# A change to a kernel

A Trainium2 kernel in raw Bass. Each change is traced through the code before it is run; then its result is given, and at the end why.

## The inputs

From the reference program:

~~~python
D_MODEL = 1024
BATCH = 1
SEQ = 512
DEPTH = 1
CTX_LEN = 256
GRID_W = 64
EPS = 1e-6
N_ATTN_HEADS = 8
ATTN_DH = 64
ATTN_DV = 2 * ATTN_DH
ATTN_QK_DIM = N_ATTN_HEADS * 2 * ATTN_DH
ATTN_V_DIM = N_ATTN_HEADS * ATTN_DV
ATTN_SCALE = ATTN_DH ** -0.5
ATTN_QBLOCK = 128
ROPE_THETA = 10000.0
ROPE_AXIS_DIM = ATTN_DH // 2
D_SSD = D_MODEL
SSD_HEADDIM = 64
SSD_HEADS = D_SSD // SSD_HEADDIM
SSD_GROUPS = 4
SSD_HPG = SSD_HEADS // SSD_GROUPS
SSD_STATE = 128
SSD_CONV_W = 3
SSD_CHUNK = 64
XBC_DIM = D_SSD + 2 * SSD_GROUPS * SSD_STATE
IN_SPLITS = (ATTN_QK_DIM, 2 * ATTN_QK_DIM, 2 * ATTN_QK_DIM + ATTN_V_DIM, 2 * ATTN_QK_DIM + ATTN_V_DIM + D_SSD, 2 * ATTN_QK_DIM + ATTN_V_DIM + D_SSD + XBC_DIM, 2 * ATTN_QK_DIM + ATTN_V_DIM + D_SSD + XBC_DIM + 2 * SSD_HEADS)
IN_COLS = IN_SPLITS[-1] + 2 * D_MODEL
N_EXPERTS = 64
EXPERT_FF = 256
SHARED_FF = 256
TOP_K = 8
N_EXPERT_GROUPS = 8
TOPK_GROUPS = 4
ROUTED_SCALE = 2.5
MOE_BLOCK = 128
DEPTH_2 = 2
HEAD_DIM = 64
def setup_inputs(seed=0):
    out = dict(first_inputs(seed))
    for name, value in second_inputs(seed + 1).items():
        if name != "x":
            out[name + "_2"] = value
    return out
def setup_inputs(seed=0):
    import zlib
    import numpy as np
    out = dict(_drawn_inputs(seed))
    spreads = {}
    factors = {'lam_k2': 2.92, 'd_skip': 2.817, 'conv_b_2': 4.95}
    for name, (base, spread) in spreads.items():
        noise = np.random.default_rng([zlib.crc32(name.encode()), seed]).standard_normal(out[name].shape)
        drawn = base * np.exp(spread * noise) if base else spread * noise
        out[name] = jnp.asarray(drawn.astype(out[name].dtype))
    for name, factor in factors.items():
        out[name] = (out[name] * factor).astype(out[name].dtype)
    return out
~~~

## The kernel

This version passes the check below. Parts that the changes do not touch are left out, as marked.

~~~python
import itertools
import numpy as np
import concourse.bass as bass
from concourse import mybir
from contextlib import ExitStack
F32 = mybir.dt.float32
ACT = mybir.ActivationFunctionType
ALU = mybir.AluOpType
AX = mybir.AxisListType.X
P = 128
D = 1024
KD = D // P
SEQ = 512
NT = SEQ // P
CTX = 256
NC = CTX // P
EPS = 1e-6
GW = 512
SLOTS = 2
F32R = mybir.dt.float32r
RAW_SLOTS, PART = 4, 2048
# ... lines 22 to 27 stand in the diff
        self.sem, self.n = sem, 0
    def __call__(self, eng, ins):
        self.n += 1
        ins.then_inc(self.sem, 1)
        eng.wait_ge(self.sem, self.n)
class Ring:
    def __init__(self, buf, landed, used):
# ... lines 35 to 39 left out
class Chip:
    def __init__(self, nc, ctx, t):
# ... lines 42 to 45 left out
        self.ps = ctx.enter_context(nc.psum_tensor("banks", [P, 8, GW], F32))
# ... lines 47 to 56 left out
        self.ring = Ring(self.sb(ctx, "weights", [P, SLOTS, KD * GW]),
                         [self.sem(f"weights_landed{i}") for i in range(SLOTS)], self.sem("weights_used"))
        self.gate = self.sb(ctx, "gate_rows", [P, 2, D])
        self.split = SplitRing(self)
# ... lines 61 to 66 left out
    def sb(self, ctx, name, shape, dt=F32, lined=True):
        if lined and shape[0] == P and int(np.prod(shape[1:])) >= 2 * P:
            self.line_up(ctx)
        self.uid += 1
        start = (self.nc.sbuf_base + 31) // 32 * 32
        tensor = ctx.enter_context(self.nc.sbuf_tensor(f"{name}_{self.uid}", shape, dt))
        self.placed[id(tensor)] = (tensor, name, start, shape)
        return tensor
    def rounded(self, tensor):
        _, name, start, shape = self.placed[id(tensor)]
        self.uid += 1
        return self.nc.alloc_sbuf_tensor_at(f"{name}_r_{self.uid}", shape, F32R, offset=start)
    def over(self, tensor, name, shape, dt, skip=0):
# ... lines 80 to 84 left out
    def sem(self, name):
        self.uid += 1
        s = self.nc.alloc_semaphore(f"{name}_{self.uid}")
        self.sems.append(s)
        return s
# ... lines 90 to 136 left out
        self.kept, self.settled, self.lent = None, False, None
# ... lines 138 to 150 left out
        self.lent = self.highs % 2
# ... lines 152 to 187 left out
    def high(self, c, act):
        if self.high_made:
            self.high_made = False
            return
        n = self.highs
        self.highs += 1
        act.wait_ge(self.landed[n % RAW_SLOTS], self.fill[n])
        if n in self.borrowed:
            act.wait_ge(self.used, self.borrowed[n][1])
        elif n - 2 in self.borrowed:
            act.wait_ge(self.used, n - 3)
        elif n >= 2:
            act.wait_ge(self.used, n - 1)
        z = self.sizes[n]
        c.nc.scalar.activation(self.pair(n)[0][:, 0:z], self.raw[n % RAW_SLOTS][:, 0:z], ACT.Copy).then_inc(self.high_ready, 1)
# ... lines 203 to 210 left out
        high, low = self.pair(n)
# ... lines 212 to 221 left out
def split_stage(c, pairs):
    nc = c.nc
    with ExitStack() as s:
        rounded = c.sem("values_rounded")
        block = s.enter_context(nc.Block())
        @block.scalar
        def _(act):
            for high, _, values in pairs:
                nc.scalar.activation(high, values, ACT.Copy).then_inc(rounded, 1)
        @block.vector
        def _(dve):
            for n, (high, low, values) in enumerate(pairs):
                dve.wait_ge(rounded, n + 1)
# ... lines 235 to 241 left out
        c.split.owed = 0
    c.nc.tensor.matmul(out, lhs[0], rhs[1], start=False, stop=False)
    return c.nc.tensor.matmul(out, lhs[1], rhs[0], start=False, stop=stop)
def warm(c, bank, n):
    for _ in range(n):
        c.nc.tensor.matmul(c.ps[:, bank, 0:P], c.ident[:], c.ident[:], start=True, stop=True)
# ... lines 248 to 314 left out
DH = 64
# ... lines 316 to 318 left out
def dilated_attention(c, triples, pair, tiles):
    nc = c.nc
    J = len(triples)
    with ExitStack() as s:
# ... lines 323 to 382 left out
        def _(act):
            for i in range(J + 4):
                if i < J:
                    act.wait_ge(biased, i + 1)
                    nc.scalar.activation(pr[:, i % 3], pr[:, i % 3], ACT.Exp, bias=nm[:, i % 3:i % 3 + 1],
                                         scale=DH ** -0.5, accum_out=total[:, i % 3:i % 3 + 1]).then_inc(expd, 1)
# ... lines 389 to 427 left out
def project_heads(c, jobs, src, ahead=None, given=None, spare=(), scratch=None, pool_work=None, beside=None, tables=None, late=None, first=None, begun=None, opened=None):
    nc = c.nc
    ready = len(begun.pairs) if begun else 0
# ... lines 431 to 434 left out
    with ExitStack() as s:
# ... lines 436 to 510 left out
        def _(act):
# ... lines 512 to 515 left out
            for i, (job, w) in enumerate(works):
# ... lines 517 to 521 left out
                if w["rope"]:
                    if r >= 2:
                        act.wait_ge(roped, r - 1)
                    nc.scalar.activation(raw[:, r % 2, 0:n], bank, ACT.Copy, scale=w.get("scale", 1.0)).then_inc(rawed, 1)
                    r += 1
                else:
                    if w.get("shape"):
                        bank = w["shape"](bank)
                    nc.scalar.activation(w["out"], bank, ACT.Copy, scale=w.get("scale", 1.0)).then_inc(left, 1)
# ... lines 531 to 533 left out
        def _(dve):
# ... lines 535 to 552 left out
            for i, (job, w) in enumerate(works):
# ... lines 554 to 557 left out
                if w["rope"]:
# ... lines 559 to 562 left out
                    nc.vector.scalar_tensor_tensor(raw_low[:, 0:n], c.ps[0:w["m"], i % 4, 0:n], w.get("scale", 1.0), raw[:, r % 2, 0:n].bitcast(F32), ALU.mult, ALU.subtract).then_inc(lowed, 1)
# ... lines 564 to 571 left out
class Rows:
# ... lines 573 to 577 left out
    def square(self, c, act, t, junk):
        c.nc.scalar.activation(junk, c.x[:, t], ACT.Square, scale=1.0 / 32, accum_out=self.mean[:, t:t + 1]).then_inc(self.squared, 1)
# ... lines 580 to 585 left out
class Turn:
    def __init__(self, c, row, xg, rs, rooted, banks, high, low):
        self.row, self.xg, self.rs, self.rooted, self.banks, self.high, self.low = row, xg, rs, rooted, banks, high, low
        self.weighted, self.turned = c.sem("turn_weighted"), c.sem("turn_turned")
        self.highs, self.lows = c.sem("turn_high"), c.sem("turn_low")
    def weigh(self, c, dve, t):
# ... lines 592 to 595 left out
        c.nc.vector.scalar_tensor_tensor(self.xg[:, t % 2], c.x[:, t], self.rs[:, t:t + 1], self.row, ALU.mult, ALU.mult).then_inc(self.weighted, 1)
    def turn(self, c, pe, t, settle=False):
        pe.wait_ge(self.weighted, t + 1)
# ... lines 599 to 647 left out
        self.c, self.res, self.rows, self.turn = c, res, rows, turn
    def act(self, act):
        c, res, rows, turn = self.c, self.res, self.rows, self.turn
# ... lines 651 to 667 left out
        c, res, rows = self.c, self.res, self.rows
# ... lines 669 to 709 left out
        c, res, rows, turn = self.c, self.res, self.rows, self.turn
# ... lines 711 to 726 left out
        c, res, rows = self.c, self.res, self.rows
# ... lines 728 to 762 left out
class TurnPlain(Turn):
    def weigh(self, c, dve, t):
# ... lines 765 to 767 left out
        c.nc.vector.tensor_scalar(self.xg[:, t % 2], c.x[:, t], self.rs[:, t:t + 1], None, ALU.mult).then_inc(self.weighted, 1)
    def block(self, c, k, t):
        return c.hT[:, k, t * P:(t + 1) * P], c.ps[:, self.banks(t, k // 4), (k % 4) * P:(k % 4 + 1) * P]
    def out_v(self, c, dve, t):
        dve.wait_ge(self.turned, 2 * t + 1)
        for k in range(4):
            to, frm = self.block(c, k, t)
            c.nc.vector.tensor_scalar(to, frm, c.scale2[:, k:k + 1], c.shift2[:, k:k + 1], ALU.mult, ALU.add)
    def out_a(self, c, act, t):
        act.wait_ge(self.turned, 2 * t + 2)
        for k in range(4, KD):
            to, frm = self.block(c, k, t)
# ... lines 780 to 782 left out
        c, res, rows, turn = self.c, self.res, self.rows, self.turn
# ... lines 784 to 812 left out
def final_product(c, pe, res, place, n):
    weights = []
# ... lines 815 to 818 left out
        high, low = weights[hf]
# ... lines 820 to 829 left out
def project_norm(c, w, groups, lhs, gain, scratch, rows_of, ahead, begun, rows_late=None):
# ... lines 831 to 833 left out
        rows, turn = rows_of(s, scratch[1])
# ... lines 835 to 872 left out
def ffn(c, l, big, src, gain, next_rows, ahead, early, store, opened, following):
    nc, t = c.nc, c.t
    w_up, w_down = t["w_up_2"][l], t["w_down_2"][l]
    with ExitStack() as s:
        gT = big.rearrange("p (k n) -> p k n", n=SEQ)
        ready = len(opened.pairs)
# ... lines 879 to 883 left out
        conv, bias = columns[:, 0:3], columns[:, 3]
# ... lines 885 to 904 left out
        own, first, second = (own_high, own_low), (src[0][:, 0:4], src[0][:, 4:8]), (src[1][:, 0:4], src[1][:, 4:8])
# ... lines 906 to 957 left out
        def _(act):
# ... lines 959 to 967 left out
            for f in range(KF + 1):
# ... lines 969 to 972 left out
                if f < KF:
                    for v in range(2):
# ... lines 975 to 978 left out
                        nc.scalar.activation(a[:, f % 2, v], c.ps[:, 2 * (f % 4) + v], ACT.Identity, scale=conv[:, 2, ch:ch + 1],
                                             bias=bias[:, ch:ch + 1]).then_inc(begun, 1)
# ... lines 981 to 1069 left out
class ForgetBeside:
    def __init__(self, c, s, fx, t, lf):
# ... lines 1072 to 1076 left out
        self.ready, self.summed, self.parted = c.sem("forget_ready"), c.sem("forget_summed"), c.sem("forget_parted")
    def sp(self, sp):
# ... lines 1079 to 1082 left out
        sp.dma_start(self.bf[:], t["b_f_2"].unsqueeze(0).to_broadcast([P, B_HEADS])).then_inc(self.landed, 16)
        sp.dma_start(fx.pick[:], t["pick"]).then_inc(self.landed, 16)
    def pe(self, pe, i, left):
# ... lines 1086 to 1091 left out
        if i == 5:
            pe.wait_ge(self.ready, 5)
# ... lines 1094 to 1098 left out
    def act(self, act, i):
        c, fx = self.c, self.fx
        if i == 3:
            act.wait_ge(self.ready, 1)
            c.nc.scalar.activation(fx.e, fx.e, ACT.Exp, scale=-1.0).then_inc(self.ready, 1)
            act.wait_ge(self.ready, 2)
            c.nc.scalar.activation(fx.e, fx.e, ACT.Ln, bias=1.0).then_inc(self.ready, 1)
# ... lines 1106 to 1108 left out
    def dve(self, dve, i, left):
        c, fx, lf = self.c, self.fx, self.lf
        if i == 2:
# ... lines 1112 to 1116 left out
            c.nc.vector.scalar_tensor_tensor(fx.e, fx.z, -1.0, fx.z, ALU.mult, ALU.max).then_inc(self.ready, 1)
        if i == 4:
            dve.wait_ge(self.ready, 3)
            for n in (0, 2):
                c.nc.vector.scalar_tensor_tensor(lf[:, :, n * B_HEADS:(n + 1) * B_HEADS], fx.z, 0.0, fx.e, ALU.min, ALU.subtract).then_inc(self.ready, 1)
# ... lines 1122 to 1163 left out
def fox(c, t, room):
# ... lines 1165 to 1169 left out
    own = slice(0, DH), slice(DH, P)
# ... lines 1171 to 1281 left out
def block2(c, out, y_dram, acc):
    nc, t = c.nc, c.t
    gains = t["norm_gains_2"]
    def row(sp, dst, src, landed):
        sp.dma_start(dst, src.to_broadcast([P, D])).then_inc(landed, 16)
# ... lines 1287 to 1290 left out
    with ExitStack() as s2:
        kept = [c.over(acc, f"weight_part{i}", [P, PART], F32R, i * PART) for i in range(2)]
        kept += [c.sb(s2, f"weight_part{i}", [P, PART], F32R) for i in range(2, 4)]
        c.split.kept = kept if c.split.highs % 2 else kept[2:4] + kept[0:2]
        rows = c.sb(s2, "norm_rows", [P, 2, D])
# ... lines 1296 to 1316 left out
        with ExitStack() as s:
            plain = c.sb(s, "oT_parts", [P, 2, KA, SEQ])
            rounded = c.rounded(plain)
# ... lines 1320 to 1322 left out
            with ExitStack() as sa:
# ... lines 1324 to 1354 left out
                for cc in range(4):
                    own = slice(cc * P, (cc + 1) * P)
# ... lines 1357 to 1437 left out
        c.split.kept = None
# ... lines 1439 to 1486 left out
SSD_H, SSD_G, SSD_P = 16, 4, 64
# ... lines 1488 to 1530 left out
def front(c, h, hc, low, lowc, lam, cond, subln, ssd_gain, yT, xt, btok, bT, cT, taps, bias, loads, conv_first):
    nc, t = c.nc, c.t
    flat = lambda a: a[:].rearrange("p a b -> p (a b)")
    with ExitStack() as s:
# ... lines 1535 to 1556 left out
        silud = c.sem("cond_silu")
# ... lines 1558 to 1561 left out
        done, rowed, columned, ready = c.sem("ada_done"), c.sem("ada_rows"), c.sem("ada_columns"), c.sem("ada_ready")
# ... lines 1563 to 1569 left out
        def place(i, z):
            to, tile = dst[i]
            return to[:, 4 * z:4 * z + 4, tile * P:(tile + 1) * P]
        @block.sync
        def _(sp):
# ... lines 1575 to 1587 left out
            sp.dma_start(lv, t["lambdas"].unsqueeze(0).to_broadcast([P, 4, 64])).then_inc(lambda_in, 16)
# ... lines 1589 to 1593 left out
        def _(pe):
# ... lines 1595 to 1611 left out
            def columns_of(i):
                pe.wait_ge(rowed, i + 1)
                if i >= 2:
                    pe.wait_ge(ready, i - 1)
# ... lines 1616 to 1618 left out
            pe.wait_ge(silud, 1)
# ... lines 1620 to 1636 left out
        def _(act):
            def square(i):
                if i:
                    act.wait_ge(summed, i)
                nc.scalar.activation(sq, src[i], ACT.Square, scale=1.0 / 32, accum_out=ss[:, i:i + 1]).then_inc(summed, 1)
# ... lines 1642 to 1644 left out
            def high(k):
                m = mcol[k // 4][:, :, k % 4]
                nc.scalar.activation(h[0][:, k], low[:, k], ACT.Identity, scale=m[:, 0, 0:1], bias=m[:, 1, 0:1]).then_inc(highs, 1)
                nc.scalar.activation(hc[0][:, k], lowc[:, k], ACT.Identity, scale=m[:, 0, 1:2], bias=m[:, 1, 1:2]).then_inc(highs, 1)
            act.wait_ge(columns_in, 16)
            nc.scalar.activation(cond[:], columns[:, COND:COND + 16].rearrange("p (k w) -> p k w", w=2), ACT.Silu).then_inc(silud, 1)
# ... lines 1651 to 1662 left out
            act.wait_ge(ready, 2)
# ... lines 1664 to 1668 left out
            act.wait_ge(ready, 4)
# ... lines 1670 to 1680 left out
        def _(dve):
            L = lambda ins: c.vlink(dve, ins)
            def scale(i):
# ... lines 1684 to 1695 left out
            def column(i):
                kind, half = 1 - i % 2, i // 2
                m = mcol[half][:, i % 2]
                at = ADA_B + 8 * kind + 4 * half
                dve.wait_ge(columned, i + 1)
                b = columns[:, at:at + 4].unsqueeze(2).to_broadcast([P, 4, 2])
                ps = c.ps[:, 2 + i % 2, 0:8].rearrange("p (k w) -> p k w", w=2)
                if kind:
                    g = columns[:, PRE_MIX + 4 * half:PRE_MIX + 4 * half + 4].unsqueeze(2).to_broadcast([P, 4, 2])
                    L(nc.vector.tensor_tensor(m, ps, b, ALU.add))
                    nc.vector.scalar_tensor_tensor(m, m, 1.0, g, ALU.add, ALU.mult).then_inc(ready, 1)
                else:
                    nc.vector.tensor_tensor(m, ps, b, ALU.add).then_inc(ready, 1)
# ... lines 1709 to 1749 left out
            dve.wait_ge(ready, 2)
# ... lines 1751 to 1762 left out
            dve.wait_ge(ready, 4)
# ... lines 1764 to 1768 left out
def ssd(c, s0, w_in, h, hc, xt, yT, drow, first):
    nc, t = c.nc, c.t
    HG = SSD_H // SSD_G
    GP = HG * SSD_P
    bT = c.sb(s0, "B_T", [P, SSD_G, CTX + SEQ])
    cT = c.sb(s0, "C_T", [P, SSD_G, SEQ])
    dt = c.sb(s0, "dt", [P, TC, 2 * SSD_H])
    da = c.sb(s0, "dt_a", [P, TC, 2 * SSD_H])
    tri = c.sb(s0, "triangles", [P, 5, P])
    LE, GT, GE, LT, ONES = range(5)
    ex = c.sb(s0, "decays", [P, TC, 6 * SSD_H])
# ... lines 1780 to 1783 left out
    column = lambda n: plan_of_rows[:, P + n:P + n + 1]
    IS_LOW, MOVES, STAYS, OWN, ONE = 0, 1, 5, 9, 11
# ... lines 1786 to 1789 left out
    def z_step(pe, g, tile, k):
        if g not in z_weights:
            z_weights[g] = [a.rearrange("p (k n) -> p k n", n=GP) for a in c.split.take(pe)]
        at = (g * NT + tile) * GP
        return mm3(c, early_z[:, at:at + GP], [a[:, k, tile * P:(tile + 1) * P] for a in h], [a[:, k] for a in z_weights[g]], k == 0, k == KD - 1)
    with ExitStack() as s:
        btok = c.sb(s, "B_tokens", [P, TC, SSD_G * P], lined=False)
        with ExitStack() as b:
            taps = c.sb(b, "taps", [P, 3, 16])
            bias = c.sb(b, "conv_bias", [P, 16])
            arow = c.sb(b, "a_row", [P, 2 * SSD_H])
            dbias = c.sb(b, "dt_bias", [P, 2 * SSD_H])
            spare = c.rounded(hs[1])
            c.split.kept = [spare[:, n] for n in range(NT)]
            def loads(sp, landed):
                sp.dma_start(arow[:], t["a_log"].rearrange("a d h -> a (d h)").to_broadcast([P, 2 * SSD_H])).then_inc(landed, 16)
                sp.dma_start(dbias[:], t["dt_bias"].rearrange("a d h -> a (d h)").to_broadcast([P, 2 * SSD_H])).then_inc(landed, 16)
                sp.dma_start(tri[:], t["tri"].rearrange("a p n -> p a n")).then_inc(landed, 16)
                sp.dma_start(drow[:], t["d_skip"].to_broadcast([P, SSD_H])).then_inc(landed, 16)
                sp.dma_start(plan_of_rows[:], t["exponent"]).then_inc(landed, 16)
                return 5
            first(btok, bT, cT, taps, bias, loads, conv_tiles(w_in))
            conv_project(c, w_in, h, hc, xt, bT, cT, btok, taps, bias, yT[:].rearrange("p k n -> p (k n)"))
            xparts = c.rounded(c.x)[:].rearrange("p t d -> p (t d)")
            exponents = xparts[:, PART:2 * PART].rearrange("p (t h n) -> p t h n", t=NT, h=HG)
            building_r = xparts[:, PART:PART + SEQ]
            building = building_r.bitcast(F32)
            sums = bT[0:96, :, 0:P]
# ... lines 1818 to 1823 stand in the diff
                c.split.buffers(c, bb)
                first_z = c.split.highs + 1
                in_place = [c.rounded(c.ring.buf)[:].rearrange("p s n -> p (s n)")[:, n * PART:(n + 1) * PART] for n in range(RAW_SLOTS)]
                high_rooms = [xparts[:, 0:PART], c.rounded(c.gate)[:].rearrange("p t d -> p (t d)")]
                for n in range(SSD_G):
                    at = first_z + n
# ... lines 1830 to 1841 left out
                def _(pe):
                    w = c.split.take(pe)
                    for bank, parts, n in ((3, hc, CTX), (2, h, SEQ)):
                        for k in range(KD):
                            last = mm3(c, c.ps[0:2 * SSD_H, bank, 0:n], [a[:, k * 32:(k + 1) * 32] for a in w], [a[:, k] for a in parts], k == 0, k == KD - 1)
# ... lines 1847 to 1854 left out
                    for half in range(2):
                        out = c.ps[:, 1 + half, 0:18 * SSD_H].rearrange("p (t n) -> p t n", t=3)
# ... lines 1857 to 1870 left out
                def _(act):
# ... lines 1872 to 1875 left out
                    for n, (bank, a, z1) in enumerate(((3, 0, CTX), (2, CTX, CTX + SEQ))):
                        act.wait_ge(across, n + 1)
                        nc.scalar.activation(raw[:, a:z1], c.ps[0:2 * SSD_H, bank, 0:z1 - a], ACT.Copy).then_inc(rawed, 1)
                    act.wait_ge(step, 2)
                    nc.scalar.activation(dt[:], dt[:], ACT.Exp, scale=-1.0).then_inc(step, 1)
                    act.wait_ge(step, 3)
                    nc.scalar.activation(dt[:], dt[:], ACT.Ln, bias=1.0).then_inc(step, 1)
                    act.wait_ge(step, 6)
                    nc.scalar.activation(z[:], z[:], ACT.Ln).then_inc(step, 1)
                    for n in range(2):
                        act.wait_ge(summed, n + 1)
                        nc.scalar.activation(ex[:, 3 * n:3 * n + 3], c.ps[:, 1 + n, 0:18 * SSD_H], ACT.Exp)
# ... lines 1888 to 1890 left out
                def _(dve):
# ... lines 1892 to 1896 left out
                    c.vlink(dve, nc.vector.tensor_tensor(z[:], c.ps[:, 0, 0:TC * 32].rearrange("p (t h) -> p t h", h=32),
                                                         dbias[:].unsqueeze(1).to_broadcast([P, TC, 32]), ALU.add))
# ... lines 1899 to 1902 left out
                    nc.vector.tensor_tensor(da[:], dt[:], arow[:].unsqueeze(1).to_broadcast([P, TC, 32]), ALU.mult).then_inc(step, 1)
                    nc.vector.tensor_scalar(z[:], dt[:], TINY, None, ALU.max).then_inc(step, 1)
        c.split.kept = None
        units = [(tile, g) for pair in ((0, 2), (1, 3)) for tile in range(NT) for g in pair]
        heads4 = lambda a: a.rearrange("p (h q) -> p h q", q=SSD_P)
        def rows_of(i):
            tile, g = units[i]
            return xt[:, tile + NC, g * GP:(g + 1) * GP]
        with ExitStack() as b:
            wt = [ex[:, :, n:n + 16] for n in (16, 48)]
            xw = c.sb(b, "x_weighted", [P, 2, D], lined=False)
            weighted = [c.sem(f"st_weighted{i}") for i in range(2)]
            outer = c.sem("st_outer")
            wt_ready = c.sem("st_weights")
            kept = c.sem("st_kept")
            termed, rounded, split = c.sem("st_terms"), c.sem("st_terms_rounded"), c.sem("st_terms_split")
            z_half = c.sem("st_z_half")
            block = b.enter_context(nc.Block())
            plan = []
            for n in range(5):
                plan.append((0, n, max(n - 1, 0), max(n - 2, 0) if n else None))
                plan.append((1, (1, 0, 5, 4, 3)[n], (3, 3, 2, 1, 0)[n], (None, 3, 3, 2, 1)[n]))
            def weighs(i):
                d, ch, _, _ = plan[i]
                return xw[:, i % 2], xt[:, ch], wt[d][:, ch]
            @block.scalar
            def _(act):
# ... lines 1930 to 1967 stand in the diff
                        nc.gpsimd.tensor_copy(masks[:, ONES], c.ident[:])
            @block.tensor
            def _(pe):
                nc.tensor.matmul(c.ps[:, 7], pick, sums, start=True, stop=True).then_inc(termed, 1)
                left = z_steps[DT_Z + KD:]
                for i, (d, ch, _, _) in enumerate(plan):
                    if i:
                        for g, tile, k in left[ST_Z * (i - 1):ST_Z * i]:
                            if (g, tile, k) == (1, 2, 0):
                                pe.wait_ge(split, 1)
# ... lines 1978 to 1984 stand in the diff
                        last = nc.tensor.matmul(c.ps[:, 2 * (i % 2) + g // 2, (g % 2) * GP:(g % 2 + 1) * GP],
# ... lines 1986 to 1991 stand in the diff
                for d in range(2):
                    nc.vector.tensor_tensor(wt[d], dt[:, :, 16 * d:16 * d + 16], wt[d], ALU.mult).then_inc(wt_ready, 1)
                for i, (d, ch, to, frm) in enumerate(plan):
                    if i >= 2:
                        dve.wait_ge(kept, i - 1)
                    new = hs[d][:, to]
                    psum = c.ps[:, 2 * (i % 2):2 * (i % 2) + 2].rearrange("p b n -> p (b n)")
                    if frm is None:
                        dve.wait_ge(outer, i + 1)
                        nc.vector.tensor_copy(new, psum).then_inc(kept, 1)
                    else:
                        L(nc.vector.tensor_tensor(new.rearrange("p (h q) -> p h q", q=SSD_P), hs[d][:, frm].rearrange("p (h q) -> p h q", q=SSD_P),
# ... lines 2004 to 2022 stand in the diff
        skipped = c.sem("so_skip")
        mixed = c.sem("so_mixed")
        diag = c.sem("so_diagonal")
        ready = c.sem("so_ready")
        z_done = c.sem("so_z")
        silud = c.sem("so_silu")
        gated = c.sem("so_gated")
        squared = c.sem("so_squared")
        lifted = c.sem("so_lifted")
        rooted = c.sem("so_rooted")
        block = s.enter_context(nc.Block())
        U = len(units)
        late = [g >= 2 for _, g in units]
# ... lines 2036 to 2042 stand in the diff
                    if i >= 2:
                        pool.wait_ge(ready, i - 1)
                    nc.gpsimd.tensor_tensor(heads4(skip[i % 2]), heads4(rows_of(i)), drow[:, HG * g:HG * (g + 1)].unsqueeze(2).to_broadcast([P, HG, SSD_P]),
                                            ALU.mult).then_inc(skipped, 1)
                j = i - 2
                if j < 0:
# ... lines 2049 to 2051 left out
                nc.gpsimd.tensor_scalar(rs[:, at], rs[:, at], EPS, None, ALU.add).then_inc(lifted, 1)
                pool.wait_ge(lifted, j + 1)
                nc.gpsimd.tensor_tensor(rs[:, at], rs[:, at], c.half[:, 0:1], ALU.pow).then_inc(rooted, 1)
        @block.tensor
        def _(pe):
            for i in range(U + 1):
                if i < U:
# ... lines 2059 to 2078 stand in the diff
                                                start=True, stop=True)
                    last.then_inc(done, 1)
                if i:
                    j = i - 1
                    b = 4 * (j % 2)
                    pe.wait_ge(mixed, j + 1)
                    for hd in range(HG):
                        last = nc.tensor.matmul(c.ps[:, b, GP + hd * SSD_P:GP + (hd + 1) * SSD_P], E[:, j % 3, 0, hd],
                                                rows_of(j)[:, hd * SSD_P:(hd + 1) * SSD_P], start=True, stop=True)
                    last.then_inc(diag, 1)
                if i < U and late[i]:
                    if tile == 0:
                        w = [a.rearrange("p (k n) -> p k n", n=GP) for a in c.split.take(pe)]
                    pe.wait_ge(expd, i + 1)
                    for k in range(KD):
                        last = mm3(c, c.ps[:, 4 * (i % 2) + 1, 0:GP], [a[:, k, tok] for a in h], [a[:, k] for a in w], k == 0, k == KD - 1)
                    last.then_inc(z_done, 1)
            pe.wait_ge(ready, U - 1)
            warm(c, 3, 14)
        @block.scalar
        def _(act):
            def square(j):
                act.wait_ge(gated, j + 1)
# ... lines 2102 to 2111 stand in the diff
                act.wait_ge(decayed, i + 1)
                nc.scalar.activation(E[:, i % 3].rearrange("p d h n -> p (d h n)"), c.ps[:, b + 1:b + 3].rearrange("p b n -> p (b n)"), ACT.Exp).then_inc(expd, 1)
                if i >= 2:
                    square(i - 2)
                if i == 4:
                    c.split.high(c, act)
                if late[i]:
                    n = lates(i)
                    act.wait_ge(z_done, n + 1)
                    nc.scalar.activation(sz[n % 2], c.ps[:, b + 1, 0:GP], ACT.Silu).then_inc(silud, 1)
# ... lines 2122 to 2124 left out
        def _(dve):
            L = lambda ins: c.vlink(dve, ins)
            def norm(j):
                dve.wait_ge(rooted, j + 1)
                nc.vector.tensor_scalar(rows_of(j), rows_of(j), rs[:, j:j + 1], None, ALU.mult)
            c.split.low(c, dve)
            for i in range(U + 1):
                j = i - 1
                if i:
# ... lines 2134 to 2136 left out
                    if j:
                        dve.wait_ge(ready, j)
                    for d in range(2):
                        last = nc.vector.tensor_tensor(heads4(off[:, d * GP:(d + 1) * GP]), heads4(c.ps[:, 4 * (j % 2) + 3, d * GP:(d + 1) * GP]),
                                                       ex[:, ch, 32 * d + HG * g:32 * d + HG * (g + 1)].unsqueeze(2).to_broadcast([P, HG, SSD_P]), ALU.mult)
                    L(last)
# ... lines 2143 to 2158 stand in the diff
                        gate = sz[lates(j) % 2]
                    else:
# ... lines 2161 to 2166 stand in the diff
                norm(j)
def exponent_rows():
    sel = np.zeros((P, EXPONENT_COLUMNS), np.float32)
    for r in range(P):
        g, d, side, part, hd = r // 32, r // 16 % 2, r // 8 % 2, r // 4 % 2, r % 4
        sign = 1.0 if (d == 0) == (side == 0) else -1.0
        sel[32 * d + 16 * d + 4 * g + hd, r] = sign
        if side:
            sel[64 + 16 * d + 4 * g + hd, r] = 1.0
        sel[r, P] = -float(part)
        for other in range(4):
            sel[r, P + 1 + other] = float(side == 0 and hd == other)
            sel[r, P + 5 + other] = float(side == 1 and hd == other)
# ... lines 2180 to 2183 left out
def z_tiles(w_in):
    GP = D // SSD_G
    return [[(KD, GP, cols(w_in, Z0 + g * GP, GP))] for g in range(SSD_G)]
def conv_tiles(w_in):
    return [[(KD, P, cols(w_in, XBC0 + n * P, P))] for n in range(16)]
def dt_tiles(w_in):
    return [[(KD, 2 * SSD_H, cols(w_in, DT0, 2 * SSD_H))]]
def conv_project(c, w_in, h, hc, xt, bT, cT, btok, taps, bias, scratch):
    nc = c.nc
    N = 16
    ALL = CTX + SEQ
    parts = lambda i: ((0, CTX), (CTX, ALL)) if i < 12 else ((CTX, ALL),)
    with ExitStack() as s:
# ... lines 2197 to 2202 left out
        silud = c.sem("cp_silu")
# ... lines 2204 to 2207 left out
        def bank(i, a):
            return c.ps[:, 2 + i % 2, 0:CTX] if a == 0 else c.ps[:, i % 2]
# ... lines 2210 to 2216 left out
        def _(pe):
            for i in range(N + 1):
# ... lines 2219 to 2226 left out
                if i and i - 1 < 12:
                    j = i - 1
                    pe.wait_ge(silud, j + 1)
# ... lines 2230 to 2240 left out
        def _(act):
            c.split.high(c, act)
            for i in range(N + 2):
                if i + 1 < N:
                    c.split.high(c, act)
                if i < N:
                    act.wait_ge(done, i + 1)
                    if i >= 2:
                        act.wait_ge(silud, i - 1)
# ... lines 2250 to 2256 left out
                    nc.scalar.activation(feature(i), ua[:, i % 2, a:], ACT.Silu).then_inc(silud, 1)
# ... lines 2258 to 2346 left out
def diff_units(c, hh, qT, qp, kh, kl, v, o_low, o_parts, lam, gcol, scratch, following, opened):
# ... lines 2348 to 2352 left out
    with ExitStack() as s:
# ... lines 2354 to 2481 left out
        def _(act):
            def take_out(m):
                act.wait_ge(out_turned, m + 1)
                nc.scalar.activation(place(o_low, m), c.ps[:, 7, 3 * P:4 * P], ACT.Copy, scale=gcol[:]).then_inc(out_full, 1)
# ... lines 2486 to 2488 left out
            for i in range(1, U + 6):
# ... lines 2490 to 2504 left out
                if 0 <= j < U:
# ... lines 2506 to 2510 left out
                    nc.scalar.activation(ob[:, j % 3], c.ps[:, 7, 2 * P:3 * P], ACT.Copy, scale=rl[:, j % 4, 0:1]).then_inc(boxed, 1)
                if j >= 3:
                    take_out(j - 3)
                if 0 <= j < U:
                    act.wait_ge(boxed, j + 1)
                    nc.scalar.activation(sq, ob[:, j % 3], ACT.Square, scale=P ** -0.5, accum_out=ss[:, j:j + 1]).then_inc(squared, 1)
# ... lines 2517 to 2547 left out
def merge(c, w_in, h, yT, o_parts, cond, early, opened):
    nc, t = c.nc, c.t
    with ExitStack() as s:
        mT = c.sb(s, "mergedT", [P, KD, SEQ])
        x_back = c.sem("x_back")
        with ExitStack() as b:
# ... lines 2554 to 2568 left out
            gates = c.sem("mg_gates")
# ... lines 2570 to 2575 left out
            STEPS = 4 * KD
# ... lines 2577 to 2588 left out
            def _(pool):
                for j in range(STEPS):
                    if j == 2:
                        for i, kind in enumerate((2, 5)):
                            nc.gpsimd.dma_start(c.gate[:, i], t["b_ada"][:, kind * D:(kind + 1) * D].to_broadcast([P, D])).then_inc(bias_in, 16)
# ... lines 2594 to 2597 left out
                for i, name in enumerate(("g_post_mix", "g_post_ffn")):
                    nc.gpsimd.dma_start(stage[i], t[name].to_broadcast([P, D])).then_inc(post_in, 16)
# ... lines 2600 to 2603 left out
            def _(pe):
# ... lines 2605 to 2614 left out
                for i in range(KD):
                    b0 = 4 * (i % 2)
                    for pair in range(2):
# ... lines 2618 to 2637 left out
                        last.then_inc(gates if pair == 0 else done, 1)
# ... lines 2639 to 2652 left out
            def _(act):
# ... lines 2654 to 2657 left out
                for i in range(KD):
# ... lines 2659 to 2661 left out
                    act.wait_ge(gates, i + 1)
# ... lines 2663 to 2677 left out
            def _(dve):
# ... lines 2679 to 2710 left out
                plan = iter(range(STEPS))
# ... lines 2712 to 2750 left out
EXPERTS, TOP_K, GROUPS, TOP_GROUPS, EF = 64, 8, 8, 4, 256
# ... lines 2752 to 2754 left out
TABLE = MOST_BLOCKS + 8
# ... lines 2756 to 2765 left out
def experts(c, s, h_dram, table, y_dram, acc, early):
# ... lines 2767 to 2775 left out
    lent = c.sb(s, "lent", [P, 5632])
# ... lines 2777 to 2796 left out
    bias, small, iota = carve([E]), carve([64 + 8]), carve([TABLE])
# ... lines 2798 to 2830 left out
        for v, (w, sem) in enumerate(((gate_w, gate_in), (up_w, up_in))):
# ... lines 2832 to 2834 left out
    def ahead(sp):
        for i, m in enumerate((0, 3, 4)):
            sp.dma_start(tri[:, i], t["tri"][m]).then_inc(landed, 16)
        sp.dma_start(bias, t["router_bias"].to_broadcast([P, E])).then_inc(landed, 16)
        sp.dma_start(pay, t["payload"]).then_inc(landed, 16)
        sp.dma_start(small, t["rank"].to_broadcast([P, 72])).then_inc(landed, 16)
        sp.dma_start(iota, t["blocks"].to_broadcast([P, TABLE])).then_inc(landed, 16)
# ... lines 2842 to 2851 left out
    tab = c.sb(s, "block_rows", [P, N, 4], I32)
# ... lines 2853 to 2861 left out
    kept, logits_turned, ranked = c.sem("ro_logits_kept"), c.sem("ro_logits_turned"), c.sem("ro_ranked")
# ... lines 2863 to 2865 left out
    sh_up, sh_silud, sh_gated, sh_down, evicted = (c.sem(f"sh_{n}") for n in ("up", "silu", "gated", "down", "evicted"))
# ... lines 2867 to 2871 left out
    up_done, silud, gated = c.sem("up_done"), c.sem("silued"), c.sem("gated")
# ... lines 2873 to 2879 left out
    with ExitStack() as sb:
# ... lines 2881 to 2885 left out
        def _(sp):
# ... lines 2887 to 2899 left out
            def weights(p, b):
# ... lines 2901 to 3040 left out
        def _(pe):
# ... lines 3042 to 3058 left out
            pe.wait_ge(kept, 1)
# ... lines 3060 to 3193 left out
        def _(act):
# ... lines 3195 to 3222 left out
            nc.scalar.activation(by_expert, c.ps[0:E, 0], ACT.Copy).then_inc(kept, 1)
# ... lines 3224 to 3241 left out
            for n in range(N + 1):
# ... lines 3243 to 3246 left out
                if n < N:
# ... lines 3248 to 3252 left out
                    nc.scalar.activation(sl[n % 2][:], c.ps[:, n % 2, 0:EF], ACT.Silu).then_inc(silud, 1)
# ... lines 3254 to 3259 left out
                if n:
# ... lines 3261 to 3268 left out
                    nc.scalar.activation(y[m % 2][:], y_bank, ACT.Copy, scale=tab[:, m, 1:2].bitcast(F32)).then_inc(y_ready, 1)
# ... lines 3270 to 3276 left out
            with act.Fori(0, n, 2) as i:
# ... lines 3278 to 3281 left out
                for p in range(2):
# ... lines 3283 to 3285 left out
                    nc.scalar.activation(y[p][:], c.ps[:, 3 - 3 * p:5 - 3 * p].rearrange("p b n -> p (b n)"), ACT.Copy, scale=give[p][:, 1:2].bitcast(F32)).then_inc(l_y_ready[p], 2)
# ... lines 3287 to 3290 left out
        def _(dve):
# ... lines 3292 to 3311 left out
            for tile in range(NT):
                other = gs[:, tile].unsqueeze(1).to_broadcast([P, GROUPS, GROUPS])
                own = gs[:, tile].unsqueeze(2).to_broadcast([P, GROUPS, GROUPS])
# ... lines 3315 to 3348 left out
            V.tensor_copy(nbw, cnt[:, 1:2].to_broadcast([E, P])).then_inc(blocked, 1)
# ... lines 3350 to 3398 left out
            for n in range(N + 1):
# ... lines 3400 to 3405 left out
                if n < N:
                    dve.wait_ge(silud, n + 1)
# ... lines 3408 to 3434 left out
def combine_norm(c, y_dram, acc, turn, rows, load_row, ahead, room):
    nc = c.nc
    HALF = TOP_K // 2
    with ExitStack() as s:
# ... lines 3439 to 3498 left out
        def _(act):
            def square(t):
# ... lines 3501 to 3503 left out
                nc.scalar.activation(junk[:], acc[:, t], ACT.Square, scale=1.0 / 32, accum_out=mean[:, t:t + 1]).then_inc(squared, 1)
# ... lines 3505 to 3622 left out
~~~

## The check

Each version is built for the chip and then run in the instruction-level simulator with its race detector on. The run must end, and the outputs must be finite and agree with the reference within bounds. A version can fail by a data race, a semaphore race, a deadlock, NaN or inf, wrong values, a read of memory that it has not written, or a refusal by the build. The simulator fills memory that was never written with NaN and refuses most reads of bytes that still belong to an earlier tile. The race detector takes semaphore waits and drains, with what follows from them, as order. Queue order serves between TensorE's matmuls and transposes, except in the row-tile case below; on another engine it does not order a compute instruction's write after an earlier compute instruction's read, whatever the distance. It also counts as data races, when nothing orders them, two engines on one PSUM bank and 32-partition quadrant, reads included; two matmuls from different row tiles of one tiling mode into one bank and quadrant; and two Pool instructions in which different Q7 cores both read or both write the same 16 partitions, the cores being counted from each operand's start partition. A wait on an engine's compute instruction covers its earlier compute instructions. Most reads of SBUF or PSUM bytes last written under another tensor's name are refused, padding included.

## Change 1, to the kernel above

~~~diff
--- before.py
+++ after.py
@@ -22,6 +22,7 @@
 LINE = 256
 EXPONENT_COLUMNS = P + 16
 DT_Z, ST_Z = 16, 6
+POOL_HEADS = 10
 TINY = 1.2e-38
 class Link:
     def __init__(self, sem):
@@ -1818,6 +1819,7 @@
             terms_r = c.rounded(bT)[:, :, P:2 * P]
             terms = terms_r.bitcast(F32)
             masks = c.rounded(tri)
+            own = c.rounded(bT)[:, :, 0:2 * P]
             with ExitStack() as bb:
                 z = c.sb(bb, "z", [P, TC, 2 * SSD_H])
                 raw = c.sb(bb, "dt_raw", [2 * SSD_H, CTX + SEQ])
@@ -1930,38 +1932,44 @@
                 def silu(n):
                     nc.scalar.activation(z_kept[:, n * GW:(n + 1) * GW], c.ps[:, 4 + n], ACT.Silu)
                 act.wait_ge(wt_ready, 2)
-                for i in range(1, len(plan), 2):
+                for i in range(len(plan)):
                     if i >= 2:
                         act.wait_ge(outer, i - 1)
                     to, rows, weights = weighs(i)
-                    for hd in range(SSD_H):
+                    for hd in range(POOL_HEADS, SSD_H):
                         at = slice(hd * SSD_P, (hd + 1) * SSD_P)
                         last = nc.scalar.activation(to[:, at], rows[:, at], ACT.Copy, scale=weights[:, hd:hd + 1])
                     last.then_inc(weighted[1], 1)
-                    if i == 1:
+                    if i == 0:
                         act.wait_ge(termed, 1)
                         nc.scalar.activation(building_r, c.ps[:, 7], ACT.Copy).then_inc(rounded, 1)
-                    if i == 5:
+                    if i == 3:
                         act.wait_ge(split, 1)
                         for hd in range(HG):
                             nc.scalar.activation(exponents[:, :, hd], terms, ACT.Identity, scale=column(MOVES + hd), bias=column(STAYS + hd))
-                act.wait_ge(z_half, 1)
-                act.wait_ge(weighted[0], 2)
-                silu(0)
-                silu(1)
-                c.split.high(c, act)
+                    if i == 4:
+                        for d in range(2):
+                            nc.scalar.activation(own[:, :, d * P:(d + 1) * P], terms, ACT.Identity, scale=column(OWN + d), bias=column(ONE + d))
+                    if i == 6:
+                        act.wait_ge(z_half, 1)
+                        act.wait_ge(weighted[0], 4)
+                        silu(0)
+                        silu(1)
+                    if i == 7:
+                        c.split.high(c, act)
                 act.wait_ge(z_half, 2)
                 silu(2)
                 silu(3)
             @block.gpsimd
             def _(pool):
                 pool.wait_ge(wt_ready, 2)
-                for i in range(0, len(plan), 2):
+                for i in range(len(plan)):
                     if i >= 2:
                         pool.wait_ge(outer, i - 1)
                     to, rows, weights = weighs(i)
-                    nc.gpsimd.tensor_tensor(to.rearrange("p (h q) -> p h q", q=SSD_P), rows.rearrange("p (h q) -> p h q", q=SSD_P),
-                                            weights.unsqueeze(2).to_broadcast([P, SSD_H, SSD_P]), ALU.mult).then_inc(weighted[0], 1)
+                    n = POOL_HEADS
+                    nc.gpsimd.tensor_tensor(heads4(to[:, 0:n * SSD_P]), heads4(rows[:, 0:n * SSD_P]), weights[:, 0:n].unsqueeze(2).to_broadcast([P, n, SSD_P]),
+                                            ALU.mult).then_inc(weighted[0], 1)
                     if i == 2:
                         nc.gpsimd.tensor_scalar(masks[:, GT], tri[:, GT], NEG, None, ALU.mult)
                         nc.gpsimd.tensor_scalar(masks[:, GE], tri[:, LT], NEG, None, ALU.mult)
@@ -1978,7 +1986,8 @@
                             last = z_step(pe, g, tile, k)
                             if k == KD - 1 and tile == NT - 1:
                                 last.then_inc(z_half, 1)
-                    pe.wait_ge(weighted[i % 2], i // 2 + 1)
+                    for made in weighted:
+                        pe.wait_ge(made, i + 1)
                     if i >= 2:
                         pe.wait_ge(kept, i - 1)
                     for g in range(SSD_G):
@@ -1986,6 +1995,8 @@
                                                 btok[:, ch, g * P:(g + 1) * P], xw[:, i % 2, g * GP:(g + 1) * GP], start=True, stop=True)
                     last.then_inc(outer, 1)
                 assert len(left) <= ST_Z * (len(plan) - 1)
+                pe.wait_ge(kept, len(plan) - 1)
+                warm(c, 0, 12)
             @block.vector
             def _(dve):
                 L = lambda ins: c.vlink(dve, ins)
@@ -2004,19 +2015,17 @@
                                                   ex[:, ch, 64 + 16 * d:80 + 16 * d].unsqueeze(2).to_broadcast([P, SSD_H, SSD_P]), ALU.mult))
                         dve.wait_ge(outer, i + 1)
                         nc.vector.tensor_tensor(new, new, psum, ALU.add).then_inc(kept, 1)
-                    if i == 2:
+                    if i == 1:
                         dve.wait_ge(rounded, 1)
                         nc.vector.scalar_tensor_tensor(terms_r, building.rearrange("p (t n) -> p t n", n=P), column(IS_LOW),
                                                        c.ps[:, 7].rearrange("p (t n) -> p t n", n=P), ALU.mult, ALU.add).then_inc(split, 1)
     with ExitStack() as s:
         E = c.sb(s, "decays_of_pairs", [P, 3, 2, HG, P])
-        own = c.sb(s, "exponent_weights", [P, 2, NT, P], F32R)
+        gates = c.sb(s, "silu_and_skip", [P, 4, GP])
         off = c.sb(s, "from_states", [P, 2 * GP])
         rs = c.sb(s, "z_rstd", [P, SSD_G * NT])
-        lent = [bT[:, i, 0:CTX] for i in range(SSD_G)]
-        sz, skip = lent[0:2], lent[2:4]
+        sz, skip = [gates[:, n] for n in (0, 1)], [gates[:, n] for n in (2, 3)]
         sq = c.sb(s, "squares", [P, GP])
-        built = c.sem("so_exponents_built")
         decayed = c.sem("so_exponents")
         done = c.sem("so_products")
         expd = c.sem("so_exp")
@@ -2036,7 +2045,6 @@
         lates = lambda i: sum(late[0:i])
         @block.gpsimd
         def _(pool):
-            pool.wait_ge(built, 1)
             for i in range(U + 2):
                 if i < U:
                     tile, g = units[i]
@@ -2059,20 +2067,18 @@
                     tile, g = units[i]
                     b = 4 * (i % 2)
                     block_rows = slice(32 * g, 32 * g + 32)
-                    if i >= 2:
-                        pe.wait_ge(ready, i - 1)
-                        if lates(i - 1):
-                            pe.wait_ge(silud, lates(i - 1))
+                    if i >= 2 and lates(i - 1):
+                        pe.wait_ge(silud, lates(i - 1))
                     tok = slice(tile * P, (tile + 1) * P)
                     for d, m in ((0, GT), (1, GE)):
                         nc.tensor.matmul(c.ps[:, b + 1 + d].rearrange("p (h n) -> p h n", n=P), masks[:, ONES], masks[:, m:m + 1].to_broadcast([P, HG, P]),
                                          start=True, stop=False)
-                    if i == 0:
-                        pe.wait_ge(built, 1)
                     for d in range(2):
-                        last = nc.tensor.matmul(c.ps[:, b + 1 + d], own[block_rows, d, tile], exponents[block_rows, tile].rearrange("p h n -> p (h n)"),
+                        last = nc.tensor.matmul(c.ps[:, b + 1 + d], own[block_rows, tile, d * P:(d + 1) * P], exponents[block_rows, tile].rearrange("p h n -> p (h n)"),
                                                 start=False, stop=True)
                     last.then_inc(decayed, 1)
+                    if i >= 2:
+                        pe.wait_ge(ready, i - 1)
                     nc.tensor.matmul(c.ps[:, b, 0:P], bT[:, g, CTX + tile * P:CTX + (tile + 1) * P], cT[:, g, tok], start=True, stop=True)
                     for d in range(2):
                         last = nc.tensor.matmul(c.ps[:, b + 3, d * GP:(d + 1) * GP], cT[:, g, tok], hs[d][:, tile, g * GP:(g + 1) * GP],
@@ -2102,10 +2108,6 @@
                 if j:
                     act.wait_ge(squared, j)
                 nc.scalar.activation(sq[:], rows_of(j), ACT.Square, scale=1.0 / 16, accum_out=rs[:, j:j + 1]).then_inc(squared, 1)
-            for d in range(2):
-                last = nc.scalar.activation(own[:, d], terms, ACT.Identity, scale=column(OWN + d), bias=column(ONE + d))
-            last.then_inc(built, 1)
-            act.wait_ge(built, 1)
             for i in range(U):
                 tile, g = units[i]
                 b = 4 * (i % 2)
@@ -2143,16 +2145,14 @@
                     L(nc.vector.tensor_tensor(off[:, 0:GP], off[:, 0:GP], off[:, GP:], ALU.add))
                     dve.wait_ge(skipped, j + 1)
                     L(nc.vector.tensor_tensor(off[:, 0:GP], off[:, 0:GP], skip[j % 2], ALU.add))
+                    dve.wait_ge(diag, j + 1)
+                    nc.vector.tensor_tensor(rows_of(j), off[:, 0:GP], c.ps[:, 4 * (j % 2), GP:2 * GP], ALU.add).then_inc(ready, 1)
                 if i < U:
                     dve.wait_ge(expd, i + 1)
                     L(nc.vector.tensor_tensor(E[:, i % 3, 0], E[:, i % 3, 0], E[:, i % 3, 1], ALU.add))
                     dve.wait_ge(done, i + 1)
                     nc.vector.tensor_tensor(E[:, i % 3, 0], E[:, i % 3, 0], c.ps[:, 4 * (i % 2), 0:P].unsqueeze(1).to_broadcast([P, HG, P]), ALU.mult).then_inc(mixed, 1)
-                if i >= 4:
-                    norm(i - 4)
                 if i:
-                    dve.wait_ge(diag, j + 1)
-                    nc.vector.tensor_tensor(rows_of(j), off[:, 0:GP], c.ps[:, 4 * (j % 2), GP:2 * GP], ALU.add).then_inc(ready, 1)
                     dve.wait_ge(ready, j + 1)
                     if late[j]:
                         dve.wait_ge(silud, lates(j) + 1)
@@ -2161,6 +2161,8 @@
                         at = (g * NT + tile) * GP
                         gate = z_kept[:, at:at + GP]
                     nc.vector.tensor_tensor(rows_of(j), rows_of(j), gate, ALU.mult).then_inc(gated, 1)
+                if i >= 4:
+                    norm(i - 4)
                 if i == 5:
                     c.split.low(c, dve)
             for j in range(U - 3, U):
~~~

### Trace

1. The diff, hunk by hunk.
 - `POOL_HEADS = 10` is new.
 - `own` becomes `c.rounded(bT)[:, :, 0:2 * P]`, replacing a separate F32R tile.
 - The state block splits each `to` between Pool (heads 0–9) and ACT (heads 10–15). The building, exponents, new `own`, and silu steps sit at trips i = 0, 3, 4, 6; `high` at 7.
 - PE waits on both `weighted` semaphores at `i + 1`, and gains `warm(c, 0, 12)` after `kept`.
 - DVE makes `split` at i == 1 rather than 2.
 - The output phase loses `built`, gains `gates` for `sz` and `skip`, moves the PE `ready` wait behind the decay matmuls, and moves the DVE `ready` add and `norm`.

2. Space and operands. The old `own` took 2·4·128·4 = 4096 bytes per partition; `gates` takes 4·256·4 = 4096. The sum is unchanged. The new `own` slice `[:, :, d*P:(d+1)*P]` has shape [128, 4, 128], the same as `terms`. The scalar pointers `column(OWN + d)` and `column(ONE + d)` were operands of the removed block also. The output dtype is F32R, which the matmul operand needs. The PE operand `own[block_rows, tile, d * P:(d + 1) * P]` is [32, 128] starting at partition 32g, matching `exponents[block_rows, tile]`.

3. The weighting split. `at = slice(hd * SSD_P, ...)` for hd 10..15 covers columns 640–1023; Pool covers 0–639 with `weights[:, 0:n]`, n = 10. The two are disjoint. Reuse of slot i % 2: both engines wait `outer >= i - 1`, so at i = 2 matmul 0 is complete; at i = 9 matmul 7 is. PE waits `i + 1` on each counter, and each engine increments its own once a trip. Ten trips give ten increments each. This closes.

4. Could the new order deadlock? After `DT_Z + KD` = 24 of 64 z steps, 40 are left: 8 of group 0 and 32 of group 1. Six go out per trip from i = 1, so step 7 (first `z_half`) falls at i = 2, step 24, which is (1, 2, 0), at i = 5, and step 39 at i = 7. ACT at i = 0 waits `termed`, PE's first instruction, then increments `rounded`. DVE at i = 1 waits `outer >= 2`, which needs both engines' second weighting and nothing later, then increments `split`. ACT at i = 3 and PE at i = 5 wait for it. ACT at i = 6 waits `z_half >= 1` from PE trip 2. There is no cycle.

5. Banks in the state block. Bank 7 holds the terms; group 1 tiles 2 and 3 use it from (1, 2, 0), behind `split`, which itself follows `rounded`. `silu(0)` and `silu(1)` read banks 4 and 5, group 0, finished with `z_half` 1. `warm(c, 0, 12)` writes bank 0 after `kept >= 9`, so i = 8's DVE reading of banks 0–1 has ended; i = 9 uses banks 2–3. This closes.

6. Bytes of the new `own`. `bT` is [128, 4, 768]. `sums` is `bT[0:96, :, 0:P]`, `terms_r` is columns 128–255, and `own` covers columns 0–255. Hence `own` with d = 0 lies on `sums`, and `own` with d = 1 lies exactly on `terms`. Is the overwriting of `sums` ordered? Its reader is the `pick` matmul, which increments `termed`; ACT waited for that at i = 0. Yes. B proper, read later as `bT[:, g, CTX + ...]`, starts at column 256 and is untouched.

7. Is the overwriting of `terms` ordered after its reads? At i = 4 ACT issues:
 `nc.scalar.activation(own[:, :, d * P:(d + 1) * P], terms, ACT.Identity, ...)` for d = 0, then for d = 1.
 The d = 0 instruction reads columns 128–255 of every group. The d = 1 instruction writes columns 128–255. Nothing stands between them: no increment, no wait, no drain. The in-place read and write of d = 1 is one instruction and matches element for element, but d = 0 is another instruction.
 Both sit on ScalarE. The Trainium skill's PSUM page calls that queue strict FIFO, which is dispatch order; the check states that on engines other than TensorE queue order does not order a write after an earlier read, whatever the distance. So the pair is unordered.

8. The four reads at i = 3 need the same test. They are `activation(exponents[:, :, hd], terms, ...)`, without increments. After them ACT at i = 4 waits `outer >= 3`, which is matmul 2; that depends on `weighted[1] >= 3`, incremented at ACT trip 2, before the reads. The increment of `weighted[1]` to 5 follows those reads in the queue, but ACT does not wait on anything derived from it before the d = 1 write. Those reads are unordered against it as well. The earliest wait implying them is `outer >= 4` at i = 5, too late. The DVE write of `terms_r` is covered by `split`.

9. The removed block wrote a separate tile, and its two activations were followed by `act.wait_ge(built, 1)` and Pool's wait before anything reused the `bT` columns. That protection covered these very reads; the new placement overwrites `terms` with no replacement.

10. Output phase. At trip i the decay matmuls write banks b+1 and b+2. Their previous reader is the `expd` activation of unit i − 2, and PE waited `mixed >= i - 1` in trip i − 1, which follows it. A late unit's silu reading is covered by `silud >= lates(i - 1)`. Banks b and b+3 are written after `ready >= i - 1`. For i = 2 this is unit 0's result; for i = 15 it is unit 13's.

11. The DVE move. At trip i, `diag` of j = i − 1 needs `mixed` j + 1, given in DVE trip j, and PE's products i, which need `ready` of i − 2, given in DVE trip i − 1. No cycle forms. `skip` reuse is held by Pool's `ready >= i - 1`. `sz` reuse is held by `square(i - 2)`, which waits `gated >= i - 1` before the silu; the verdict does not need it.

12. Weighing. Counts, banks, space and the output phase close. The fault is the ScalarE d = 1 write into `terms` after the d = 0 read, and after the four exponent reads, with no wait on ScalarE between that covers them. It exists on every schedule. In-order execution would likely give right numbers, so the forecast is a report from the race detector on SBUF rather than wrong values.

Verdict before the run: it fails with a data race (chance of passing: 6 in 100).

### Result

The version passed the check. It also gave the right result on a Trainium2 chip.

## Why change 1 passed

A near version failed with a data race:

~~~text
PsumBankConflict: PSUM bank conflict (core 0): PE WRITE(banks) and the earlier DVE READ(banks) both use PSUM bank 0, partitions 0-31, and nothing orders them: the earlier instruction is DVE instruction #190 and engine PE is only synchronized with DVE instructions through #185.
Prior Instruction I-2928 : DVE TensorTensor wait:S[so_diagonal_132]>=1 out=[dt.float32@x_ssd_39_set+2048:[[6144, 128], [1, 256]]] in=[dt.float32@from_states_123_set:[[512, 128], [1, 256]], dt.float32@banks_set+256:[[4096, 128], [1, 256]]] op=AluOpType.add  update:S[so_ready_133]++1
[cut]
~~~

From that version to this one:

~~~diff
--- before.py
+++ after.py
@@ -2078,7 +2078,7 @@
                                                 start=False, stop=True)
                     last.then_inc(decayed, 1)
-                    nc.tensor.matmul(c.ps[:, b, 0:P], bT[:, g, CTX + tile * P:CTX + (tile + 1) * P], cT[:, g, tok], start=True, stop=True)
                     if i >= 2:
                         pe.wait_ge(ready, i - 1)
+                    nc.tensor.matmul(c.ps[:, b, 0:P], bT[:, g, CTX + tile * P:CTX + (tile + 1) * P], cT[:, g, tok], start=True, stop=True)
                     for d in range(2):
                         last = nc.tensor.matmul(c.ps[:, b + 3, d * GP:(d + 1) * GP], cT[:, g, tok], hs[d][:, tile, g * GP:(g + 1) * GP],
~~~

The pass rests on where PE waits in the output loop. At i = 2, b is 0 again. DVE's add for unit 0 reads `c.ps[:, 4 * (j % 2), GP:2 * GP]`, which is bank 0, and increments `ready`. The product into `c.ps[:, b, 0:P]` writes the same bank in other columns. The near version issued it above `pe.wait_ge(ready, i - 1)`. Its message names that pair: PE's write against DVE #190, which waits `so_diagonal` >= 1 and updates `so_ready`, while PE was synchronized only through #185. Here the wait comes first.

The deciding rule is that two engines may not use one bank and quadrant unordered. The check and the PSUM page of the Trainium skill both state it, and disjoint columns do not help. The decay matmuls may stay above the wait. Banks b+1 and b+2 are freed by `mixed`, waited for in the previous trip and following the Exp read, and by `silud` for a late unit.

The ACT overwrite of `terms` by `own` was not reported. Its d = 1 instruction reads exactly the bytes that it writes. That the detector then compares only against this newest read is likely, but no message shows it. The chip result was right, which fits the skill's strict FIFO for ScalarE.

The trace in hindsight. Steps 7, 8 and 12 went wrong. Step 7 took `nc.scalar.activation(own[:, :, d * P:(d + 1) * P], terms, ACT.Identity, ...)` at d = 1 as a certain report against the d = 0 read, and step 8 added the exponent reads. Both found correctly that no wait covering the reads stands between, and the check's sentence on queue order, taken literally, supports them. The run did not report it.

What was left untested is whether an instruction that itself reads the very bytes it overwrites is judged against older reads of its own engine. Step 7 saw that read and set it aside because d = 0 is "another instruction". The printed lines show the exact overlap, but not the detector's bookkeeping, so "every schedule" in step 12 was too strong. Step 12 itself expected right numbers from in-order execution.

Step 10 closed the true risk correctly: bank b is written after `ready >= i - 1`. It did not say that bank b, unlike b+1 and b+2, needs that wait. Step 8 also misnamed a wait. `outer >= 4` at i = 5 rests on `weighted[1]` reaching 4, which trip 3 increments before the exponent reads, so the first ACT wait that implies those reads is `outer >= 5` at i = 6. That is still too late for the d = 1 write at i = 4. The other recounted numbers hold.

To carry over. When a PSUM wait is moved later past some matmuls, list for each matmul now above it the last reader of its whole bank, other columns included, and the wait that covers that reader. An unordered same-engine overwrite by an instruction that also reads the same bytes is a possible report, not a certain one.
